# A change to a kernel

A Trainium2 kernel in raw Bass. Each change is traced through the code before it is run; then its result is given, and at the end why.

## The inputs

From the reference program:

~~~python
D_MODEL = 1024
BATCH = 1
SEQ = 256
DEPTH = 2
CHUNK = 128
N_SGU_GROUPS = 8
SGU_WIDTH = D_MODEL
SGU_GROUP = SGU_WIDTH // N_SGU_GROUPS
DIFF_HEAD_DIM = 64
N_DIFF_HEADS = D_MODEL // (2 * DIFF_HEAD_DIM)
DIFF_QK_WIDTH = N_DIFF_HEADS * 2 * DIFF_HEAD_DIM
DIFF_V_WIDTH = N_DIFF_HEADS * 2 * DIFF_HEAD_DIM
Q_BLOCK = 128
ROPE_THETA = 10000.0
N_BRANCH = 2
IN_WIDTH = 2 * SGU_WIDTH + 2 * DIFF_QK_WIDTH + DIFF_V_WIDTH + N_BRANCH * D_MODEL
SPLITS = [SGU_WIDTH, 2 * SGU_WIDTH, 2 * SGU_WIDTH + DIFF_QK_WIDTH,
          2 * SGU_WIDTH + 2 * DIFF_QK_WIDTH,
          2 * SGU_WIDTH + 2 * DIFF_QK_WIDTH + DIFF_V_WIDTH]
D_FF = 2816
ALPHA = (2.0 * DEPTH) ** 0.25
BETA = (8.0 * DEPTH) ** -0.25
LN_EPS = 1e-5
CHUNK_2 = 64
HEAD_DIM = 64
NORM_EPS = 1e-6
D_RWKV = D_MODEL // 2
N_RWKV_HEADS = D_RWKV // HEAD_DIM
D_CONV = D_MODEL // 2
CONV_WIDTH = 31
LORA_DECAY = 64
LORA_ICLR = 64
LORA_GATE = 128
GN_EPS = 1e-5 * HEAD_DIM
CONV_LN_EPS = 1e-5
N_C_LAYERS = DEPTH // 2
def setup_inputs(seed=0):
    out = dict(first_inputs(seed))
    for name, value in second_inputs(seed + 1).items():
        if name != "x":
            out[name + "_2"] = value
    return out
def setup_inputs(seed=0):
    import zlib
    import numpy as np
    out = dict(_drawn_inputs(seed))
    spreads = {}
    factors = {'gate_b': 8.0,
     'sgu_ln_g': 8.0,
     'sgu_ln_b': 8.0,
     'sgu_b': 8.0,
     'diff_ln_g': 8.0,
     'a_lnx_g_2': 4.812,
     'a_lnx_b_2': 3.525,
     'b_ln_g_2': 3.396,
     'b_ln_b_2': 3.613,
     'c_q_norm_g_2': 7.673,
     'c_k_norm_g_2': 8.0}
    for name, (base, spread) in spreads.items():
        noise = np.random.default_rng([zlib.crc32(name.encode()), seed]).standard_normal(out[name].shape)
        drawn = base * np.exp(spread * noise) if base else spread * noise
        out[name] = __import__('jax').numpy.asarray(drawn.astype(out[name].dtype))
    for name, factor in factors.items():
        out[name] = (out[name] * factor).astype(out[name].dtype)
    return out
~~~

## The kernel

This version passes the check below. Parts that the changes do not touch are left out, as marked.

~~~python
import math
from contextlib import ExitStack, contextmanager
import numpy as np
import concourse.bass as bass
import concourse.mybir as mybir
P = 128
T = 256
TB = T // P
D = 1024
KT = D // P
FF = 2816
STEP = 256
STEPS = FF // STEP
DEPTH = 2
HALF = 512
SLOTS = 6
UNIT = 2048
LN_EPS = 1e-5
RMS_EPS = 1e-6
ALPHA = (2.0 * DEPTH) ** 0.25
GROUPS = 8
DHEADS = 8
HD = 64
ROPE_THETA = 10000.0
NEG = -1e30
IN1 = 7168
COL_U, COL_Q, COL_V, COL_G = 0, 2048, 4096, 5120
RH = 8
LORA = 256
RW = 512
# ... lines 31 to 36 stand in the diff
DIFF_GENS = (11, 7)
class Counts:
    def __init__(self, engine, held):
        self.engine, self.held, self.loops = engine, held, []
        self.seen = {n: 1 for n in STARTED}
    def so_far(self, name):
        v = self.seen.get(name, 0)
        for i, per_pass in self.loops:
            if per_pass.get(name, 0):
                v = i * per_pass[name] + v
        return v
    def count(self, name, k=1):
        self.seen[name] = self.seen.get(name, 0) + k
    def next(self, name, k=1):
        self.count(name, k)
        return self.so_far(name)
    def hold(self):
        self.engine.sem_inc(self.held, 1)
    @contextmanager
    def loop(self, n, which):
        per_pass = PER_PASS.get(which, {})
        before = dict(self.seen)
        self.hold()
        with self.engine.Fori(0, n) as i:
            self.loops.append((i, per_pass))
            yield i
            self.loops.pop()
        grew = {k: v - before.get(k, 0) for k, v in self.seen.items() if v != before.get(k, 0)}
        assert grew == per_pass, (which, grew)
        for k, v in grew.items():
            self.seen[k] = before.get(k, 0) + n * v
PER_PASS = {
    "sp ffn": {"lo0": 1, "lo1": 1, "lo2": 1},
    "act ffn": {"ld0": 32, "used0": 1, "ld1": 32, "used1": 1, "ht_tr": 1, "ld2": 16, "used2": 1},
    "dve ffn": {"hi0": 1, "used0": 1, "lo0": 1, "hi1": 1, "used1": 1, "lo1": 1, "h_silu": 2, "ht_hi": 1, "hi2": 1, "used2": 1,
        "lo2": 1},
    "pe ffn": {"lo0": 1, "lo1": 1, "h_ready": 1, "ht_ready": 1, "lo2": 1},
}
USED = ("x", "w_in", "gate_b", "sgu_ln_g", "sgu_ln_b", "sgu_w", "sgu_b", "lam", "diff_ln_g", "w_branch", "w_out",
        "ffn_w1", "ffn_w3", "ffn_w2", "ln_g", "ln_b",
        "norm_gains_2", "ffn_w_gate_2", "ffn_w_up_2", "ffn_w_down_2", "a_w_in_2", "a_shift_mu_2",
        "a_decay_up_2", "a_decay_base_2", "a_iclr_up_2", "a_iclr_base_2", "a_gate_up_2", "a_k_k_2", "a_k_a_2",
        "a_r_k_2", "a_lnx_g_2", "a_lnx_b_2", "b_conv_w_2", "b_conv_b_2", "b_ln_g_2", "b_ln_b_2", "ab_w_out_2",
        "c_w_in_2", "c_forget_bias_2", "c_q_norm_g_2", "c_k_norm_g_2", "c_w_out_2")
def program(nc, a, out):
    f32, f32r, bf16 = mybir.dt.float32, mybir.dt.float32r, mybir.dt.bfloat16
    ACT = mybir.ActivationFunctionType
    ALU = mybir.AluOpType
    X = mybir.AxisListType.X
    ds = bass.ds
    ctx = ExitStack()
    ctx.enter_context(nc.allow_non_contiguous_dma("small parameters"))
    def sb(name, shape, dt=f32):
        return ctx.enter_context(nc.sbuf_tensor(name, shape, dt))
# ... lines 91 to 94 left out
    wh = [sb(f"wh{s}", [P, UNIT], f32r)[:, :] for s in range(4)]
# ... lines 96 to 103 left out
    hTh = [sb("hTh", [P, 2, T], f32r)]
    hTl = [sb("hTl", [P, 2, T], f32r)]
# ... lines 106 to 117 left out
    bank = [ctx.enter_context(nc.psum_tensor(f"bank{i}", [P, HALF], f32)) for i in range(8)]
    def part(at, *shape):
        n = int(np.prod(shape))
# ... lines 121 to 131 left out
    for s, (f_at, h_at, l_at) in enumerate(((4096, 6144, 8192), (0, 10240, 12288)), 4):
        wf.append(part(f_at, UNIT))
        wh.append(over(f"wh{s}", h_at, UNIT)[:, :])
        wl.append(over(f"wl{s}", l_at, UNIT)[:, :])
    hTh.append(over("hTh1", 2048, 2, T))
    hTl.append(over("hTl1", 2560, 2, T))
# ... lines 138 to 171 left out
    new("held", "start_ld", "const_ld", "warm", "zeros", "first_hi", "first_lo", "half", "pre_var", "pre_rstd")
# ... lines 173 to 181 left out
    new("sq", "x_new", "done", "head_var", "head_rstd", "c_ld", "sel_ready", "fsq", "fabs", "fln", "cumT_ready", "eT1_tr", "eT1_ready")
# ... lines 183 to 188 left out
    SEM = {n: ctx.enter_context(nc.semaphore(n)) for n in names}
# ... lines 190 to 210 left out
    convw = part(14848, 4, 32)
    conv_b = part(14336, RW)
    k_grams = [part(at, 4, 2, P) for at in (0, 1024, 4096, 5120)]
    b_grams = [part(at, 4, P) for at in (10240, 10752, 8192, 8704)]
    w_s = part(13312, TB, RW)
    u_s = part(2048, TB, RW)
    y_rwkv = part(6144, TB, RW)
    y_conv = part(7168, TB, RW)
    y_sq = part(9216, TB, RW)
    yflat = y[:, :, :].rearrange("p b n -> p (b n)")
    def two(t):
        return t.rearrange("p (b n) -> p b n", b=TB)
    lora_q, lora_p, lora_m = (two(yflat[:, j * 512:(j + 1) * 512]) for j in range(3))
    loraT = yflat[:, 1536:2048].rearrange("p (w t) -> p w t", w=2)
    gluT = yflat[:, 0:4 * (CONV - 1 + T)].rearrange("p (c t) -> p c t", c=4)
    conv_g = yflat[:, 1152:1152 + RW]
    lora_up = hid[:, :, :].rearrange("p b n -> p (b n)")
    gate_up = sil[:, :, :].rearrange("p b n -> p (b n)")
    lnx_g, lnx_b = lora_up, gate_up
    k_k, k_a = (nc.alloc_sbuf_tensor_at(f"row{j}", [P, RW], f32, offset=hT_at + 4 * RW * j)[:, :] for j in range(2))
    mu_v, r_k = k_k, k_a
    gflat = gains[:, :, :].rearrange("p a n -> p (a n)")
    pair_t, pair_m = gflat[:, 0:P], gflat[:, P:2 * P]
    merge_m = [pair_m] + [gflat[:, (2 + m) * P:(3 + m) * P] for m in range(6)]
    gram_m = gflat[:, 8 * P:10 * P].rearrange("p (w t) -> p w t", w=2)
    cum_in, cum_ex = gflat[:, 10 * P:11 * P], gflat[:, 11 * P:12 * P]
    tot_m = gflat[:, 12 * P:12 * P + 2]
    h_sum, h_rstd, bonus = (gflat[:, 1544 + 16 * j:1560 + 16 * j] for j in range(3))
    tot_s = gflat[:, 1592:1596]
    state = k_k.rearrange("p (q n) -> p q n", q=4)
    N_t, D_t, DT_t, Z_t = ([wf[s][:, g * HALF:(g + 1) * HALF].rearrange("p (a t) -> p a t", a=4) for g in range(4)]
                           for s in (0, 3, 2, 1))
    rows_T = [nc.alloc_sbuf_tensor_at(f"rows_T{b}", [P, 4, 4, P], f32, offset=xT_at + 4 * KT * T * b) for b in range(TB)]
    ROW_A, ROW_R, ROW_B, ROW_K = range(4)
    start_bank, first_dt, z_bank, fill_bank = (1, 3, 4, 5), (6, 7, 4, 5), (1, 3), (0, 2)
    FILLS = [(kind, 4 * b + n if kind == "key" else 2 * b + n) for b in range(TB) for kind, count in (("beta", 2), ("key", 4))
             for n in range(count)]
    def merge_group(i):
        return 2 * (i // 12) + i % 2
    def merge_level(i):
        return i % 12 // 2 + 1
    def heads(t):
        return t.rearrange("p (h n) -> p h n", n=HD)
    def per_head(t):
        return t.rearrange("p (h a) -> p h a", a=1).broadcast_to([P, RH, HD])
    def both(t):
        return t.rearrange("p (a n) -> p a n", a=1).broadcast_to([P, TB, t.shape[1]])
    def four(t):
        return t.rearrange("p (a n) -> p a n", a=1).broadcast_to([P, 4, P])
    fqkT = part(0, 2, 8, T)
    fval = part(4096, TB, D)
    fgate = part(6144, TB, D)
    fsq_k = [fgate[:, b, HALF:D] for b in range(TB)]
    sel = part(12288, FOX, P)
# ... lines 265 to 271 stand in the diff
    fabs = hid.rearrange("p b n -> p (b n)")[0:FOX, 0:T]
# ... lines 273 to 279 stand in the diff
        c = Counts(sp, SEM["held"])
        def load(s, *pieces):
            sp.wait_ge(SEM[f"lo{s}"], c.so_far(f"lo{s}"))
            c.count(f"lo{s}")
            for dst, src in pieces:
                sp.dma_start(dst, src).then_inc(SEM[f"ld{s}"], 16)
        def rows(w):
            return w.rearrange("(k p) n -> p k n", p=P)
        def up_unit(w1, w3, j, s, h):
            dst = wf[s].rearrange("p (k n) -> p k n", k=4)
            load(s, *((dst[:, :, m * STEP:(m + 1) * STEP],
                       rows(w)[:, 4 * h:4 * h + 4, ds(j * STEP, STEP)]) for m, w in enumerate((w1, w3))))
        def up(w1, w3, j, s):
            for h in range(2):
                up_unit(w1, w3, j, s + h, h)
        def down(w2, j, s=2):
            load(s, (wf[s].rearrange("p (k n) -> p k n", k=2), rows(w2[ds(j * STEP, STEP), :])))
        def half_panel(w, col, s, h):
            load(s, (wf[s].rearrange("p (k n) -> p k n", k=4), rows(w)[:, 4 * h:4 * h + 4, ds(col, HALF)]))
        def panel(w, col, pair):
            for h in range(2):
                half_panel(w, col, 2 * pair + h, h)
        def ffn(w1, w3, w2, led=False, next_led=False, first=False):
            if not led:
                up(w1, w3, 0, 4)
            if not next_led:
                up(w1, w3, 1, 0)
            down(w2, 0)
            if first:
                constants_in()
            down(w2, STEPS - 1, 3)
            with c.loop(STEPS - 2, "sp ffn") as j:
                up(w1, w3, j + 2, 0)
                down(w2, j + 1)
        def constants_in():
            for dst, src in ((mhalf[:, :], a["c_mhalf"]), (cs, a["c_rope"]), (tri, a["c_tri"]), (laminit, a["c_laminit"]),
                             (negm_f, a["c_negm"]), (identb_f, a["c_identb"])):
                sp.dma_start(dst, src).then_inc(SEM["const_ld"], 16)
        sp.dma_start(ident[:, :], a["c_ident"]).then_inc(SEM["start_ld"], 16)
        sp.dma_start(x[:, :, :], a["x"][0].rearrange("(b p) n -> p b n", p=P)).then_inc(SEM["start_ld"], 16)
        for n in STARTED:
            sp.sem_inc(SEM[n], 1)
        for l in range(DEPTH):
            w1, w3, w2 = (a[n][l] for n in ("ffn_w1", "ffn_w3", "ffn_w2"))
            w_in, w_br, w_out = (a[n][l] for n in ("w_in", "w_branch", "w_out"))
            ffn(w1[0], w3[0], w2[0], first=l == 0)
            for n, pair in enumerate((2, 0, 1, 0, 1, 0, 1, 0, 1, 0, 1, 0, 1)):
                panel(w_in, n * HALF, pair)
            panel(w_br[0], 0, 0)
            panel(w_in, 13 * HALF, 1)
            panel(w_br[0], HALF, 1)
            for p in range(2):
                panel(w_br[1], p * HALF, p)
            sp.wait_ge(SEM["hb_ready"], c.next("hb_ready", TB))
# ... lines 334 to 364 left out
        load(4, (wf[4][:, 0:KT * FOX].rearrange("p (k n) -> p k n", k=KT), rows(wc)[:, :, 4 * D:4 * D + FOX]))
        for col, pair in ((HALF, 0), (D + HALF, 1), (2 * D + HALF, 0), (3 * D, 0), (3 * D + HALF, 1)):
            panel(wc, col, pair)
# ... lines 368 to 376 left out
    def _(pool):
# ... lines 378 to 425 left out
        copy = pool.tensor_copy
# ... lines 427 to 448 left out
            pool.dma_start(dst, src).then_inc(SEM["ab_ld"], 16)
        pool.wait_ge(SEM["pool"], c.next("pool"))
        def shift(dst, src, got):
            pool.wait_ge(SEM["q_ready"], c.next("q_ready"))
            pool.dma_start(dst[1:P, :, :], src[0:P - 1, :, :]).then_inc(SEM[got], 16)
            pool.dma_start(dst[0:1, 1, :], src[P - 1:P, 0, :]).then_inc(SEM[got], 16)
        shift(lora_p, lora_q, "prev0_ld")
        for dst, src in ((gate_up, a["a_gate_up_2"][0]), (k_a, bcast_row(a["a_k_a_2"], RW)),
                         (iclr_base, bcast_row(a["a_iclr_base_2"], RW))):
            pool.dma_start(dst, src).then_inc(SEM["ab_ld"], 16)
        shift(kp, kq, "prev1_ld")
        for dst, src in ((convw_rows[0:31, :], a["b_conv_w_2"][0]), (convw_rows[31:32, :], a["b_conv_b_2"]),
                         (mu_r, bcast_row(mu[0:1, 0:RW], RW))):
            pool.dma_start(dst, src).then_inc(SEM["ab_ld"], 16)
        pool.wait_ge(SEM["kk_ready"], c.next("kk_ready"))
        pool.dma_start(mu_v, bcast_row(mu[0:1, 2 * RW:3 * RW], RW)).then_inc(SEM["late_ld"], 16)
        power(h_rstd, h_sum, 16, "head_var", "head_rstd")
        pool.wait_ge(SEM["k_new"], c.next("k_new"))
        pool.wait_ge(SEM["g_ready"], c.next("g_ready", TB))
        for dst, src in ((r_k, bcast_row(a["a_r_k_2"].rearrange("o h n -> o (h n)"), RW)),
                         (conv_g, bcast_row(a["b_ln_g_2"], RW)), (conv_b, bcast_row(a["b_ln_b_2"], RW)),
                         (lnx_g, bcast_row(a["a_lnx_g_2"], RW)), (lnx_b, bcast_row(a["a_lnx_b_2"], RW))):
            pool.dma_start(dst, src).then_inc(SEM["late_ld"], 16)
        shift(kp, kq, "prev0_ld")
        def product(dst, s0, s1, op=ALU.mult):
            pool.tensor_tensor(dst, s0, s1, op).then_inc(SEM["made"], 1)
            pool.wait_ge(SEM["made"], c.next("made"))
        shift(kp, kq, "prev1_ld")
        pool.wait_ge(SEM["late_ld"], c.next("late_ld", 16 * 6))
        pool.wait_ge(SEM["rk_ready"], c.next("rk_ready"))
        product(r_t, r_t, k_new)
        pool.tensor_tensor(r_t, r_t, both(r_k), ALU.mult).then_inc(SEM["rk_made"], 1)
        pool.wait_ge(SEM["bonus_done"], c.next("bonus_done"))
        for b in range(TB):
            product(heads(r_t[:, b, :]), heads(rv_t[:, b, :]), per_head(bonus[:, 8 * b:8 * b + 8]))
        product(r_t, r_t, both(lnx_b), ALU.add)
        product(r_t, r_t, g_t)
        pool.tensor_tensor(g_t, g_t, both(lnx_g), ALU.mult).then_inc(SEM["post_made"], 1)
        power(h_rstd[:, 0:8], h_sum[:, 0:8], 8, "head_var", "head_rstd")
        for b in range(TB):
            norm(b)
        power(h_rstd[:, 8:16], h_sum[:, 8:16], 8, "head_var", "head_rstd")
        pool.wait_ge(SEM["ya_ready"], c.next("ya_ready", TB))
        two_norms(0, 3, 0, 4)
        two_norms(0, 5, 1, 0)
        loads = [(fbias, a["c_forget_bias_2"].rearrange("o d -> d o")), (ones_c, a["c_ones"][0:FOX, 0:1])]
        for w, n in enumerate(("c_q_norm_g_2", "c_k_norm_g_2")):
            for m in range(2):
                loads.append((qk_gain[m * HD:(m + 1) * HD, w:w + 1], a[n].rearrange("o d -> d o")))
        for dst, src in loads:
            pool.dma_start(dst, src).then_inc(SEM["c_ld"], 16)
        two_norms(1, 1, 1, 2)
        def head_norms():
# ... lines 502 to 512 stand in the diff
        gains_load(g2[1, 5:6, :], g2[1, 5:6, :])
        for b in range(TB):
            norm(b)
    @block.scalar
    def _(act):
        c = Counts(act, SEM["held"])
        def prep(s, dmas=1):
            act.wait_ge(SEM[f"ld{s}"], c.next(f"ld{s}", 16 * dmas))
            act.wait_ge(SEM[f"used{s}"], c.so_far(f"used{s}"))
            c.count(f"used{s}")
            act.activation(wh[s], wf[s], ACT.Copy).then_inc(SEM[f"hi{s}"], 1)
        def take_x(b, banks=(6, 7)):
            for r in range(2):
                act.wait_ge(SEM["tr"], c.next("tr"))
                act.activation(xTh[:, 4 * r:4 * r + 4, b * P:(b + 1) * P],
                               bank[banks[r]][:, :].rearrange("p (k t) -> p k t", k=4), ACT.Copy).then_inc(SEM["xt_hi"], 1)
        def silu(b, bk):
            act.activation(sil[:, b, :], bank[bk][:, 0:STEP], ACT.Silu).then_inc(SEM["h_silu"], 1)
        def first_up(b, bk):
            act.wait_ge(SEM["up"], c.next("up"))
            silu(b, bk)
        def take_hidden(b, i):
            act.wait_ge(SEM["ht_tr"], c.next("ht_tr"))
            act.activation(hTh[i][:, :, b * P:(b + 1) * P],
                           bank[6][:, :].rearrange("p (k t) -> p k t", k=2)[:, :, b * P:(b + 1) * P], ACT.Copy)\
               .then_inc(SEM["ht_hi"], 1)
        def square_sum(b):
            if b == 0:
                act.wait_ge(SEM["half"], c.next("half"))
            else:
                act.wait_ge(SEM["used3"], c.so_far("used3"))
            for h in range(2):
                act.activation(y[:, b, h * HALF:(h + 1) * HALF], bank[2 * b + h][:, :], ACT.Square,
                               accum_out=ssq[:, 2 * b + h:2 * b + h + 1]).then_inc(SEM["sq"], 1)
        def new_square_sum(b):
            act.wait_ge(SEM["x_new"], c.next("x_new"))
            act.activation(y[:, b, :], x[:, b, :], ACT.Square, accum_out=ssq[:, 2 * b:2 * b + 1]).then_inc(SEM["sq"], 1)
        LN, RMS, LN_RMS = (False, False), (True, True), (False, True)
        def skewed_head(before):
            if before[0]:
                square_sum(1)
            prep(1, 2)
            prep(2)
            if before[1]:
                new_square_sum(1)
            first_up(0, 4)
            take_hidden(0, 1)
            first_up(0, 5)
            take_x(1)
            take_hidden(0, 0)
            act.wait_ge(SEM["used5"], c.so_far("used5"))
            silu(1, 4)
            take_hidden(1, 1)
# ... lines 566 to 571 left out
        def take_both(i):
            act.wait_ge(SEM["ht_tr"], c.next("ht_tr"))
            act.activation(hTh[i][:, :, :], bank[6][:, :].rearrange("p (k t) -> p k t", k=2), ACT.Copy)               .then_inc(SEM["ht_hi"], 1)
        def first_head():
# ... lines 576 to 581 left out
            act.activation(wh[4][:, 0:half], wf[4][:, 0:half], ACT.Copy).then_inc(SEM["first_hi"], 1)
            act.activation(wh[4][:, half:UNIT], wf[4][:, half:UNIT], ACT.Copy).then_inc(SEM["hi4"], 1)
# ... lines 584 to 599 left out
        def ffn(before, after):
# ... lines 601 to 605 left out
            with c.loop(STEPS - 3, "act ffn"):
# ... lines 607 to 612 left out
                act.activation(hTh[0][:, :, :], bank[6][:, :].rearrange("p (k t) -> p k t", k=2), ACT.Copy)\
# ... lines 614 to 659 left out
        def preps(pair):
            prep(2 * pair)
            prep(2 * pair + 1)
# ... lines 663 to 868 left out
        def norm_in(s, at, half, squares=fsq):
# ... lines 870 to 907 left out
        act.activation(wh[4][:, 0:KT * FOX], wf[4][:, 0:KT * FOX], ACT.Copy).then_inc(SEM["hi4"], 1)
# ... lines 909 to 965 left out
    def _(dve):
        c = Counts(dve, SEM["held"])
        def low(s):
# ... lines 969 to 971 left out
            dve.tensor_tensor(wl[s], wf[s], wh[s].bitcast(f32), ALU.subtract).then_inc(SEM[f"lo{s}"], 1)
        def lows(pair):
            low(2 * pair)
            low(2 * pair + 1)
        def settle(ins):
            ins.then_inc(SEM["dve"], 1)
            dve.wait_ge(SEM["dve"], c.next("dve"))
# ... lines 979 to 987 left out
        def take_hidden(b, i):
            dve.wait_ge(SEM["ht_hi"], c.next("ht_hi"))
            at = slice(b * P, (b + 1) * P)
            dve.tensor_tensor(hTl[i][:, :, at], bank[6][:, :].rearrange("p (k t) -> p k t", k=2)[:, :, at],
                              hTh[i][:, :, at].bitcast(f32), ALU.subtract).then_inc(SEM["ht_ready"], 1)
# ... lines 993 to 997 left out
        def moments(src, b):
            for h in range(2):
                ins = dve.bn_stats(stats[:, h, :], src[:, b, h * HALF:(h + 1) * HALF])
            settle(ins)
            c.hold()
            settle(dve.bn_aggr(mv[:, b, :], stats[:, :, :].rearrange("p a b -> p (a b)")))
            dve.tensor_scalar(ve[:, b:b + 1], mv[:, b, 1:2], LN_EPS, None, ALU.add).then_inc(SEM["var"], 1)
        def normalise(dst, src, gb, b, to):
            settle(dve.scalar_tensor_tensor(src[:, b, :], src[:, b, :], mv[:, b, 0:1], gb[:, 0, :], ALU.subtract, ALU.mult))
# ... lines 1007 to 1020 left out
        class LayerNorm:
            def __init__(self, then_rms=False):
                self.then_rms, self.last, self.to_rms = then_rms, False, then_rms
            def variance(self, b):
# ... lines 1025 to 1028 left out
                settle(ins)
# ... lines 1030 to 1039 left out
        class RmsNorm:
            def __init__(self, factor, last=False):
                self.factor, self.last, self.to_rms = factor, last, not last
            def variance(self, b):
# ... lines 1044 to 1046 left out
                settle(dve.tensor_tensor(ssq[:, 2 * b:2 * b + 1], ssq[:, 2 * b:2 * b + 1], ssq[:, 2 * b + 1:2 * b + 2], ALU.add))
                dve.tensor_scalar(ve[:, b:b + 1], ssq[:, 2 * b:2 * b + 1], 1.0 / (D * self.factor ** 2),
                                  RMS_EPS / self.factor ** 2, ALU.mult, ALU.add).then_inc(SEM["var"], 1)
            def scaled(self, b):
# ... lines 1051 to 1056 left out
                settle(ins)
# ... lines 1058 to 1064 left out
        def take_both(i):
            dve.wait_ge(SEM["ht_hi"], c.next("ht_hi"))
            dve.tensor_tensor(hTl[i][:, :, :], bank[6][:, :].rearrange("p (k t) -> p k t", k=2),
                              hTh[i][:, :, :].bitcast(f32), ALU.subtract).then_inc(SEM["ht_ready"], 1)
        def first_head(half):
# ... lines 1070 to 1072 left out
            dve.tensor_tensor(wl[4][:, 0:cols], wf[4][:, 0:cols], wh[4][:, 0:cols].bitcast(f32), ALU.subtract)\
# ... lines 1074 to 1077 left out
            dve.tensor_tensor(wl[4][:, cols:UNIT], wf[4][:, cols:UNIT], wh[4][:, cols:UNIT].bitcast(f32), ALU.subtract)\
# ... lines 1079 to 1117 left out
        def ffn(before, after, half, first=False):
# ... lines 1119 to 1123 left out
            with c.loop(STEPS - 3, "dve ffn"):
# ... lines 1125 to 1130 left out
                dve.tensor_tensor(hTl[0][:, :, :], bank[6][:, :].rearrange("p (k t) -> p k t", k=2),
                                  hTh[0][:, :, :].bitcast(f32), ALU.subtract).then_inc(SEM["ht_ready"], 1)
# ... lines 1133 to 1164 left out
        dve.memset(sil[:, 0, 0:P], 0.0).then_inc(SEM["zeros"], 1)
        for l in range(DEPTH):
# ... lines 1167 to 1186 left out
            settle(dve.tensor_tensor(lam4[:, :, 0, :], lam4[:, :, 0, :], lam4[:, :, 1, :], ALU.mult))
            dve.tensor_reduce(lam_c[:, 0:2], lam4[:, :, 0, :], X, ALU.add).then_inc(SEM["lam_s"], 1)
            for n in range(4):
                p, at = n % 2, 1 - n % 2
                dve.wait_ge(SEM[f"used{2 * at + 1}"], c.so_far(f"used{2 * at + 1}"))
                for b in range(TB):
                    src = bank[2 * b + at][:, :].rearrange("p (h m d) -> p h m d", m=2, d=HD // 2)
                    r2 = rope2.rearrange("p (h m d) -> p h m d", m=2, d=HD // 2)
                    cos = cs[:, 0:1, b, :].broadcast_to([P, 8, HD])
# ... lines 1196 to 1198 left out
                    for m in range(2):
                        ins = dve.tensor_tensor(r2[:, :, m, :], src[:, :, 1 - m, :],
                                                sin[:, :, m, :].broadcast_to([P, 8, HD // 2]), ALU.mult)
# ... lines 1202 to 1204 left out
                    else:
                        settle(ins)
# ... lines 1207 to 1210 left out
            settle(dve.tensor_tensor(lam_c[:, 2:3], lam_c[:, 1:2], lam_c[:, 0:1], ALU.subtract))
            settle(dve.tensor_tensor(lam_c[:, 2:3], lam_c[:, 2:3], laminit[:, l, 0:1], ALU.subtract))
            for r in range(2):
                dve.wait_ge(SEM["sgw_tr"], c.next("sgw_tr"))
                dve.tensor_tensor(sgu_wT[:, 4 * r:4 * r + 4, :], bank[4 + r][:, :].rearrange("p (g t) -> p g t", g=4),
                                  tri[:, :].rearrange("p (a t) -> p a t", a=1).broadcast_to([P, 4, P]), ALU.mult)\
# ... lines 1217 to 1237 left out
            def combine():
                dve.wait_ge(SEM["e_ready"], c.next("e_ready", 4))
                settle(dve.reciprocal(att[:, 8:12], att[:, 4:8]))
                settle(dve.tensor_scalar(att[:, 9:12:2], att[:, 9:12:2], lam_c[:, 2:3], None, ALU.mult))
                dve.tensor_scalar(e_t[:, 1, 0:P], e_t[:, 1, 0:P], att[:, 9:10], None, ALU.mult)
                settle(dve.tensor_scalar(e_t[:, 1, P:P + T], e_t[:, 1, P:P + T], att[:, 11:12], None, ALU.mult))
# ... lines 1244 to 1272 left out
            settle(dve.tensor_scalar(orstd, orstd, laminit[:, l, 1:2], None, ALU.mult))
            dve.wait_ge(SEM["o_out"], c.next("o_out", 8))
            yh = y[:, :, :].rearrange("p b (h e) -> p (b h) e", e=P)
            def heads_out(b):
                hs = slice(8 * b, 8 * b + 8)
                settle(dve.tensor_tensor(yh[:, hs, :], yh[:, hs, :],
                                         orstd[:, hs].rearrange("p (h a) -> p h a", a=1).broadcast_to([P, 8, P]), ALU.mult))
                dve.tensor_tensor(yh[:, hs, :], yh[:, hs, :], dgain.rearrange("p (a e) -> p a e", a=1).broadcast_to([P, 8, P]),
                                  ALU.mult).then_inc(SEM["hb_ready"], 1)
            def gate_out(br, p, b):
# ... lines 1283 to 1291 left out
                else:
                    settle(ins)
# ... lines 1294 to 1336 left out
        def unmixed(dst, mu, at, s=None):
# ... lines 1338 to 1355 left out
        settle(mixed_in(k_new, kp, "prev1_ld"))
# ... lines 1357 to 1360 left out
        settle(dve.tensor_reduce(h_sum, kq.rearrange("p b (h n) -> p (b h) n", n=HD), X, ALU.add))
# ... lines 1362 to 1372 left out
        settle(dve.tensor_tensor(kk_h, kk_h, h_rstd.rearrange("p (h a) -> p h a", a=1).broadcast_to([P, 16, HD]), ALU.mult))
# ... lines 1374 to 1384 left out
        settle(dve.scalar_tensor_tensor(kq, beta, -1.0, both(k_a), ALU.add, ALU.mult))
# ... lines 1386 to 1390 left out
        settle(dve.scalar_tensor_tensor(beta, beta, -1.0, kappa, ALU.mult, ALU.mult))
# ... lines 1392 to 1397 left out
        settle(mixed_in(r_t, kp, "prev0_ld"))
# ... lines 1399 to 1431 left out
        def take_gram(f):
# ... lines 1433 to 1435 left out
            if kind == "key":
                dve.tensor_tensor(k_grams[n // 2][:, 2 * (n % 2):2 * (n % 2) + 2, :, :],
                                  o.rearrange("p (a w t) -> p a w t", a=2, w=2),
                                  gram_m.rearrange("p (a w) t -> p a w t", a=1).broadcast_to([P, 2, 2, P]), ALU.mult)\
# ... lines 1440 to 1443 left out
        def centred(b):
            dve.wait_ge(SEM["y_mm"], c.next("y_mm"))
            s, o = h_sum[:, 8 * b:8 * b + 8], bank[2 + b][:, :]
            settle(dve.tensor_reduce(s, heads(o), X, ALU.add))
            settle(dve.tensor_scalar(s, s, -1.0 / HD, None, ALU.mult))
            dve.tensor_tensor(heads(y_rwkv[:, b, :]), heads(o), per_head(s), ALU.add).then_inc(SEM["yc_ready"], 1)
        def first_state():
# ... lines 1451 to 1454 left out
            for o in range(2):
                f = slice(o * HD, (o + 1) * HD)
                ins = dve.scalar_tensor_tensor(state[f, :, f], bank[0][f, 0:256].rearrange("p (q n) -> p q n", q=4),
                                               1.0 / small_scale, tot_s[f, :].rearrange("p (q a) -> p q a", a=1).broadcast_to([HD, 4, HD]),
# ... lines 1459 to 1489 left out
        def spread(b):
            dve.wait_ge(SEM["yc_sq"], c.next("yc_sq"))
            s = h_sum[:, 8 * b:8 * b + 8]
            settle(dve.tensor_reduce(s, heads(y_sq[:, b, :]), X, ALU.add))
            dve.tensor_scalar(s, s, 1.0 / HD, GN_EPS, ALU.mult, ALU.add).then_inc(SEM["head_var"], 1)
        def gated_y(b):
            t = y_rwkv[:, b, :]
            dve.wait_ge(SEM["head_rstd"], c.next("head_rstd"))
            settle(dve.tensor_tensor(heads(t), heads(t), per_head(h_rstd[:, 8 * b:8 * b + 8]), ALU.mult))
            settle(dve.tensor_tensor(t, t, g_t[:, b, :], ALU.mult))
            dve.tensor_tensor(t, t, r_t[:, b, :], ALU.add).then_inc(SEM["ya_ready"], 1)
        def conv_stats(b):
            settle(dve.bn_stats(stats[:, 0, :], bank[6 + b][:, :]))
            c.hold()
            settle(dve.bn_aggr(mv[:, b, :], stats[:, 0, :]))
            dve.tensor_scalar(ve[:, b:b + 1], mv[:, b, 1:2], LN_EPS, None, ALU.add).then_inc(SEM["var"], 1)
            settle(dve.scalar_tensor_tensor(y_conv[:, b, :], bank[6 + b][:, :], mv[:, b, 0:1], conv_g, ALU.subtract, ALU.mult))
# ... lines 1507 to 1540 left out
        def head_squares(squares=fsq):
            for b in range(TB):
                dve.wait_ge(SEM["fsq"], c.next("fsq"))
                settle(dve.tensor_reduce(fss[:, b, :], squares[b].rearrange("p (h d) -> p h d", d=HD), X, ALU.add))
                dve.tensor_scalar(fss[:, b, :], fss[:, b, :], 1.0 / HD, RMS_EPS, ALU.mult, ALU.add).then_inc(SEM["head_var"], 1)
        def scale_heads(half):
            for b in range(TB):
                dve.wait_ge(SEM["head_rstd"], c.next("head_rstd"))
                t = y[:, b, half * HALF:(half + 1) * HALF].rearrange("p (h d) -> p h d", d=HD)
                dve.tensor_tensor(t, t, frs[:, b, :].rearrange("p (h a) -> p h a", a=1).broadcast_to([P, 8, HD]), ALU.mult)\
                   .then_inc(SEM["rope"], 1)
        def norm_heads(half):
            head_squares()
            scale_heads(half)
        def half_x(b, r, bk):
            dve.wait_ge(SEM["xt_hi"], c.next("xt_hi"))
            at = slice(4 * r, 4 * r + 4), slice(b * P, (b + 1) * P)
            dve.tensor_tensor(xTl[:, at[0], at[1]], bank[bk][:, :].rearrange("p (k t) -> p k t", k=4),
                              xTh[:, at[0], at[1]].bitcast(f32), ALU.subtract).then_inc(SEM["xt_ready"], 1)
        def maxima(h):
            q = h % 2
            dve.wait_ge(SEM[f"s_ready{q}"], c.next(f"s_ready{q}"))
            for j in range(4):
                at = slice(0, P) if j < 2 else slice(P, P + T)
                ins = dve.tensor_reduce(fatt[q][:, j:j + 1], bank[score_banks[q][j % 2]][:, at], X, ALU.max, negate=True)
            ins.then_inc(SEM["smax"], 1)
        def inverses(h):
            dve.wait_ge(SEM["e_ready"], c.next("e_ready", 4))
            settle(dve.reciprocal(fatt[h % 2][:, 8:12], fatt[h % 2][:, 4:8]))
        def take_turned():
            dve.wait_ge(SEM["eT1_tr"], c.next("eT1_tr"))
            dve.tensor_copy(feT[:, 1, :, :], bank[7][:, 0:384].rearrange("p (k t) -> p k t", k=3)).then_inc(SEM["eT1_ready"], 1)
        def take_output(h):
            dve.wait_ge(SEM["o_ready"], c.next("o_ready"))
            dve.tensor_tensor(y[:, :, h * P:(h + 1) * P].rearrange("p b (m e) -> p b m e", m=2),
                              bank[6][:, 0:T].rearrange("p (b m e) -> p b m e", b=TB, m=2),
                              fatt[h % 2][:, 8:12].rearrange("p (b m a) -> p b m a", b=TB, a=1).broadcast_to([P, TB, 2, HD]),
                              ALU.mult).then_inc(SEM["o_out"], 1)
            c.count("o_out")
        def gate_outputs(half):
            dve.wait_ge(SEM["gen0"], c.next("gen0"))
            dve.wait_ge(SEM["o_out"], c.so_far("o_out"))
            at = slice(half * HALF, (half + 1) * HALF)
            for b in range(TB):
                dve.tensor_tensor(y[:, b, at], y[:, b, at], fgate[:, b, at], ALU.mult).then_inc(SEM["hb_ready"], 1)
        head_squares()
        c.count("gen1")
        dve.wait_ge(SEM["hi4"], c.next("hi4"))
        c.count("used4")
        at = slice(0, KT * FOX)
        dve.tensor_tensor(wl[4][:, at], wf[4][:, at], wh[4][:, at].bitcast(f32), ALU.subtract).then_inc(SEM["lo4"], 1)
        scale_heads(0)
        head_squares(fsq_k)
        scale_heads(1)
        c.count("gen0")
        dve.wait_ge(SEM["c_ld"], c.next("c_ld", 16 * 7))
        settle(dve.tensor_scalar(qk_gain[:, 0:1], qk_gain[:, 0:1], HD ** -0.5, None, ALU.mult))
        dve.wait_ge(SEM["used4"], c.so_far("used4"))
        dve.tensor_scalar(flog, bank[1][0:FOX, 0:T], fbias, None, ALU.add).then_inc(SEM["gen1"], 1)
        dve.wait_ge(SEM["gen1"], c.next("gen1"))
        dve.scalar_tensor_tensor(fabs, flog, -1.0, flog, ALU.mult, ALU.max).then_inc(SEM["fabs"], 1)
        lows(0)
# ... lines 1603 to 1608 stand in the diff
        c.count("gen0")
        lows(1)
        maxima(0)
        low(0)
        inverses(0)
        c.count("gen0")
        norm_heads(1)
        maxima(1)
        take_turned()
        low(1)
        inverses(1)
        take_output(0)
        maxima(2)
        take_turned()
        low(2)
        inverses(2)
        take_output(1)
        c.count("gen0")
        norm_heads(1)
        maxima(3)
        take_turned()
        low(3)
        low(0)
        inverses(3)
        take_output(2)
        c.count("gen0")
        maxima(4)
        take_turned()
        low(1)
        inverses(4)
        take_output(3)
        maxima(5)
        take_turned()
        low(0)
        inverses(5)
        take_output(4)
        maxima(6)
        take_turned()
        gate_outputs(0)
        low(1)
        inverses(6)
        take_output(5)
        maxima(7)
        take_turned()
        low(2)
        inverses(7)
        take_output(6)
        half_x(0, 0, 4)
        half_x(1, 0, 5)
        take_turned()
        take_output(7)
        gate_outputs(1)
        low(3)
        half_x(0, 1, 7)
# ... lines 1663 to 1676 left out
    def _(pe):
# ... lines 1678 to 1682 left out
        def tile(s, k, q, b, o):
            r = slice(q * HALF, (q + 1) * HALF)
            t = slice(b * P, (b + 1) * P)
            return three(o, xTh[:, k, t], xTl[:, k, t], wh[s][:, r], wl[s][:, r], k == 0, k == KT - 1)
        def unit(s, h, b, o, tiles=(0, 1, 2, 3)):
# ... lines 1688 to 1700 left out
        def free(at, taken=True):
# ... lines 1702 to 1706 left out
        def panel(pair, at):
            free(at)
            for h in range(2):
                whole_unit(2 * pair + h, h, outs(at))
# ... lines 1711 to 1726 left out
        def down(s, i, b, ks, first=False, last=False):
            t = slice(b * P, (b + 1) * P)
            for k in ks:
                for n in range(2):
                    r = slice(k * D + n * HALF, k * D + (n + 1) * HALF)
                    ins = three(bank[2 * b + n][:, :], hTh[i][:, k, t], hTl[i][:, k, t], wh[s][:, r], wl[s][:, r],
# ... lines 1733 to 1863 left out
        pe.wait_ge(SEM["zeros"], c.next("zeros"))
# ... lines 1865 to 2013 left out
        for k in range(KT):
            for b in range(TB):
                t = slice(b * P, (b + 1) * P)
                r = slice(k * 256, (k + 1) * 256)
                ins = three(bank[2 * b][:, 0:256], xTh[:, k, t], xTl[:, k, t], wh[0][:, r], wl[0][:, r], k == 0, k == KT - 1)
# ... lines 2019 to 2027 left out
        for at, m in ((6, cum_in), (4, cum_ex)):
# ... lines 2029 to 2045 left out
        def turn_rows(g, pair, bk):
            for i in range(2):
                q = 2 * (g % 2) + i
                for w, t in enumerate(pair):
# ... lines 2050 to 2194 left out
        def turn_half(src, bk):
            for q in range(4):
                ins = pe.transpose(bank[bk][:, q * P:(q + 1) * P], src[:, q * P:(q + 1) * P], ident[:, :])
            ins.then_inc(SEM["tr"], 1)
        def part_unit(s, h, b, bk, start, stop):
            if b == 0:
                pe.wait_ge(SEM[f"lo{s}"], c.next(f"lo{s}"))
            t = slice(b * P, (b + 1) * P)
            for q in range(4):
                k = 4 * h + q
                r = slice(q * HALF, (q + 1) * HALF)
                ins = three(bank[bk][:, :], xTh[:, k, t], xTl[:, k, t], wh[s][:, r], wl[s][:, r], start and q == 0, stop and q == 3)
            if b:
                ins.then_inc(SEM[f"used{s}"], 1)
            return ins
        busy(14, 1, ident[:, :])
        pe.wait_ge(SEM["yb_ready"], c.next("yb_ready"))
        turn_half(y_conv[:, 0, :], 6)
        busy(4, 1, ident[:, :])
        pe.wait_ge(SEM["ya_ready"], c.next("ya_ready"))
        turn_half(y_rwkv[:, 0, :], 4)
        x_in()
        part_unit(1, 1, 0, 0, True, False)
        pe.wait_ge(SEM["yb_ready"], c.next("yb_ready"))
        turn_half(y_conv[:, 1, :], 7)
        part_unit(2, 1, 0, 1, True, False)
        pe.wait_ge(SEM["ya_ready"], c.next("ya_ready"))
        turn_half(y_rwkv[:, 1, :], 5)
        x_in()
        x_in()
        part_unit(0, 0, 0, 0, False, True)
        part_unit(3, 0, 0, 1, False, True).then_inc(SEM["half"], 1)
        part_unit(1, 1, 1, 2, True, False)
        pe.wait_ge(SEM["yc_ready"], c.next("yc_ready", TB))
        part_unit(2, 1, 1, 3, True, False)
        x_in()
        part_unit(0, 0, 1, 2, False, True)
        turn(0, y, "x_ready")
        part_unit(3, 0, 1, 3, False, True)
        ffn(y, "x_ready", y)
        ffn(y, "x_ready", y)
        into_mixer(y)
        def turn_heads(half, banks=(6, 7)):
            for b in range(TB):
                pe.wait_ge(SEM["rope"], c.next("rope"))
                for q in range(4):
                    ins = pe.transpose(bank[banks[b]][:, q * P:(q + 1) * P],
                                       y[:, b, half * HALF + q * P:half * HALF + (q + 1) * P], ident[:, :])
                ins.then_inc(SEM["rope_tr"], 1)
        def heads_in():
            pe.wait_ge(SEM["qk_ready"], c.next("qk_ready", 2))
        def scores(h):
            q = h % 2
            for at, t, n in ((0, slice(0, P), P), (P, slice(P, T), T)):
# ... lines 2249 to 2256 stand in the diff
                for m in range(2):
                    ins = pe.matmul(o[m][:, n - P:n], identb, negm, start=False, stop=True)
            ins.then_inc(SEM[f"s_ready{q}"], 1)
        def turn_pairs():
            pe.wait_ge(SEM["e_ready"], c.next("e_ready", 4))
            pe.wait_ge(SEM["o_out"], c.so_far("o_out"))
            c.count("o_out")
            for m, bk, to in ((1, 7, "eT1_tr"), (0, 6, "a_tr")):
                for j in range(3):
                    ins = pe.transpose(bank[bk][:, j * P:(j + 1) * P], fe_t[:, m, j * P:(j + 1) * P], ident[:, :])
                ins.then_inc(SEM[to], 1)
        def outputs(h):
            pe.wait_ge(SEM["aT_ready"], c.next("aT_ready"))
            pe.wait_ge(SEM["eT1_ready"], c.next("eT1_ready"))
            for b in range(TB):
                for m in range(2):
                    o = bank[6][:, (2 * b + m) * HD:(2 * b + m + 1) * HD]
                    for j in range(b + 1):
                        ins = pe.matmul(o, feT[:, m, b + j, :], fval[:, j, h * P + m * HD:h * P + (m + 1) * HD],
                                        start=(j == 0), stop=(j == b))
            ins.then_inc(SEM["o_ready"], 1)
        def half_turn(b, r, bk):
            pe.wait_ge(SEM["hb_ready"], c.next("hb_ready"))
            for q in range(4):
                k = 4 * r + q
                ins = pe.transpose(bank[bk][:, q * P:(q + 1) * P], y[:, b, k * P:(k + 1) * P], ident[:, :])
            ins.then_inc(SEM["tr"], 1)
        free(1)
        pe.wait_ge(SEM["lo4"], c.next("lo4"))
        for k in range(KT):
            r = slice(k * FOX, (k + 1) * FOX)
            ins = three(bank[1][0:FOX, 0:T], wh[4][:, r], wl[4][:, r], xTh[:, k, :], xTl[:, k, :], k == 0, k == KT - 1)
        ins.then_inc(SEM["used4"], 1)
        free(0)
        whole_unit(2, 0, outs(0))
        turn_heads(0)
        whole_unit(3, 1, outs(0))
        heads_in()
        turn_heads(1)
        pe.wait_ge(SEM["gen1"], c.so_far("gen1"))
        free(0)
        whole_unit(0, 0, outs(0))
        heads_in()
        pe.wait_ge(SEM["cumT_ready"], c.next("cumT_ready"))
        pe.wait_ge(SEM["sel_ready"], c.next("sel_ready"))
        scores(0)
        whole_unit(1, 1, outs(0))
        scores(1)
        turn_pairs()
        free(0)
        whole_unit(2, 0, outs(0))
        outputs(0)
        scores(2)
# ... lines 2310 to 2328 left out
        turn_pairs()
        whole_unit(1, 1, outs(0))
        outputs(4)
        scores(6)
        turn_pairs()
        free(0)
        whole_unit(2, 0, outs(0))
        outputs(5)
        scores(7)
        turn_pairs()
        whole_unit(3, 1, outs(0))
        outputs(6)
        half_turn(0, 0, 4)
        half_turn(1, 0, 5)
        turn_pairs()
        x_in()
        unit(0, 0, 0, bank[1][:, :])
        outputs(7)
        free(0, False)
        unit(2, 0, 0, bank[0][:, :])
        half_turn(0, 1, 7)
        half_turn(1, 1, 6)
        for _ in range(2):
            x_in()
        unit(1, 1, 0, bank[1][:, :])
        unit(3, 1, 0, bank[0][:, :]).then_inc(SEM["half"], 1)
        x_in()
        unit(0, 0, 1, bank[3][:, :])
        unit(2, 0, 1, bank[2][:, :])
        unit(1, 1, 1, bank[3][:, :])
        turn(0, y, "x_ready")
        unit(3, 1, 1, bank[2][:, :])
        ffn(y, "x_ready", None)
    ctx.close()
def constants():
    f = np.float32
    def bf16(t):
        return (t.astype(f).view(np.uint32) >> 16).astype(np.uint16).view(f)
    pos = np.arange(T, dtype=f)
    inv = (f(ROPE_THETA) ** (-np.arange(0, HD, 2, dtype=f) / f(HD))).astype(f)
    ang = pos[:, None] * inv[None, :]
    cos, sin = np.cos(ang).astype(f), np.sin(ang).astype(f)
    rope = np.stack([np.concatenate([cos, cos], 1), np.concatenate([-sin, sin], 1)])
    r = np.arange(P)
    lam = np.array([0.8 - 0.6 * math.exp(-0.3 * l) for l in range(DEPTH)])
    before, up_to = r[:, None] < r[None, :], r[:, None] <= r[None, :]
    first = r[:, None] < HD
    masks = []
    for m in range(7):
        n = 1 << m
        merged = (r[:, None] // (2 * n) == r[None, :] // (2 * n)) & (r[:, None] // n % 2 == 1) & (r[None, :] // n % 2 == 0)
        masks.append((merged | (r[:, None] == r[None, :])).astype(f))
    masks = [masks[0].T] + masks + [2.0 ** 40 * before, 2.0 ** 40 * up_to, up_to.astype(f) - first, before.astype(f) - first,
# ... lines 2382 to 2388 stand in the diff
        "c_rope": np.ascontiguousarray(rope.reshape(2, TB, P, HD).transpose(2, 0, 1, 3)),
        "c_tri": (r[:, None] <= r[None, :]).astype(f),
        "c_laminit": np.ascontiguousarray(np.broadcast_to(np.stack([lam, 1 - lam], 1).astype(f), (P, DEPTH, 2))),
        "c_negm": bf16(np.concatenate([np.zeros((P, P)), np.where(r[None, :] <= r[:, None], 0, NEG)], 1)),
        "c_identb": bf16(np.eye(P)),
    }
def kernel(**inputs):
    import concourse.bacc as bacc
    from concourse.bass_utils import run_bass_kernel_spmd
    nc = bacc.Bacc("TRN2", target_bir_lowering=False, num_devices=1)
    arrays = {n: np.ascontiguousarray(v) for n, v in inputs.items() if n in USED}
    arrays.update(constants())
    f32 = mybir.dt.float32
    a = {n: nc.dram_tensor(f"in_{n}", v.shape, f32, kind="ExternalInput").ap() for n, v in arrays.items()}
    out = nc.dram_tensor("out", (1, T, D), f32, kind="ExternalOutput").ap()
    program(nc, a, out)
    got = run_bass_kernel_spmd(nc, [{f"in_{n}": v for n, v in arrays.items()}], core_ids=[0])
    return got.results[0]["out"]
~~~

## The check

Each version is built for the chip and then run in the instruction-level simulator with its race detector on. The run must end, and the outputs must be finite and agree with the reference within bounds. A version can fail by a data race, a semaphore race, a deadlock, NaN or inf, wrong values, a read of memory that it has not written, or a refusal by the build. The simulator fills memory that was never written with NaN and refuses most reads of bytes that still belong to an earlier tile.

## Change 1, to the kernel above

~~~diff
--- before.py
+++ after.py
@@ -31,6 +31,7 @@
 CONV = 31
 GN_EPS = 1e-5 * HD
 FOX = 16
+SEL = P
 DECAY = -math.exp(-0.5)
 STARTED = [f"{n}{s}" for n in ("lo", "used") for s in range(SLOTS)] + [
     "gen0", "gen1", "s_ready0", "s_ready1", "a_ready", "a_tr", "o_out"]
@@ -265,7 +266,8 @@
     fe_t = part(12288, 2, 384)
     feT = part(13056, 2, 3, P)
     fatt = [part(13824 + 16 * q, 16) for q in range(2)]
-    cumh, cuml = hTh[0][0:FOX, 0, :], hTl[0][0:FOX, 0, :]
+    cum = hTh[0][0:SEL, 0, :]
+    cumh, cuml = hTh[0][0:FOX, 0, :], hTh[0][32:32 + FOX, 0, :]
     fbias = part(14368, 1)[0:FOX, :]
     ones_c = part(14400, 1)[0:FOX, :]
     flog = part(14576, T)[0:FOX, :]
@@ -273,7 +275,7 @@
     qk_gain = part(14448, 2)
     fss = part(14832, TB, 8)
     frs = part(14848, TB, 8)
-    selr = wh[5][0:FOX, :].rearrange("p (a t) -> p a t", a=FOX)
+    selr = wh[5][0:SEL, :].rearrange("p (a t) -> p a t", a=FOX)
     fsq = (rope1, rope2)
     @block.sync
     def _(sp):
@@ -502,11 +504,11 @@
             for b in range(TB):
                 power(frs[:, b, :], fss[:, b, :], 8, "head_var", "head_rstd")
         pool.wait_ge(SEM["used5"], c.next("used5", 3))
-        pool.dma_start(sel[0:FOX, :, :], a["c_sel"]).then_inc(SEM["c_ld"], 16)
+        pool.dma_start(sel[0:SEL, :, :], a["c_sel"]).then_inc(SEM["c_ld"], 16)
         head_norms()
         head_norms()
         pool.wait_ge(SEM["c_ld"], c.next("c_ld", 16 * 7))
-        copy(selr, sel[0:FOX, :, :]).then_inc(SEM["sel_ready"], 1)
+        copy(selr, sel[0:SEL, :, :]).then_inc(SEM["sel_ready"], 1)
         head_norms()
         head_norms()
         two_norms(1, 3, 1, 4)
@@ -1603,6 +1605,7 @@
         dve.wait_ge(SEM["fln"], c.next("fln"))
         settle(dve.scalar_tensor_tensor(flog, flog, 0.0, fabs, ALU.min, ALU.subtract))
         settle(dve.tensor_tensor_scan(fabs, ones_c.broadcast_to([FOX, T]), flog, 0.0, ALU.mult, ALU.add))
+        settle(dve.memset(cum.bitcast(f32), 0.0))
         settle(dve.tensor_scalar(cumh, fabs, -1.0, None, ALU.mult))
         dve.scalar_tensor_tensor(cuml, fabs, -1.0, cumh.bitcast(f32), ALU.mult, ALU.subtract)\
            .then_inc(SEM["cumT_ready"], 1)
@@ -2249,8 +2252,7 @@
                 o = [bank[score_banks[q][m]][:, at:at + n] for m in range(2)]
                 for m in range(2):
                     pair = selr[:, 2 * h + m, :]
-                    pe.matmul(o[m], pair, cumh[:, 0:n], start=True, stop=False)
-                    pe.matmul(o[m], pair, cuml[:, 0:n], start=False, stop=False)
+                    pe.matmul(o[m], pair, cum[:, 0:n], start=True, stop=False)
                 for m in range(2):
                     f = slice(m * HD, (m + 1) * HD)
                     pe.matmul(o[m], fqkT[f, 0, h, t], fqkT[f, 1, h, 0:n], start=False, stop=False)
@@ -2382,7 +2384,8 @@
                                     ~first, first]
     return {
         "c_masks": np.concatenate([np.asarray(m, f) for m in masks], 1),
-        "c_sel": np.broadcast_to(np.eye(FOX, dtype=f)[:, :, None], (FOX, FOX, P)).copy(),
+        "c_sel": np.broadcast_to(((r[:, None] < 48) & (r[:, None] // 16 != 1) & (r[:, None] % 16 == r[None, 0:FOX])).astype(f)
+                                 [:, :, None], (SEL, FOX, P)).copy(),
         "c_ones": np.ones((P, P), f),
         "c_ident": np.eye(P, dtype=f),
         "c_mhalf": np.concatenate([np.full((P, P), -0.5, f), np.full((P, 1), HD ** -0.5, f)], 1),
~~~

### Trace

1. The diff, hunk by hunk.
- Hunk 1 adds `SEL = P`, which is 128.
- Hunk 2 adds `cum = hTh[0][0:SEL, 0, :]`, a float32r view [128, 256], and moves `cuml` from `hTl[0][0:16]` to `hTh[0][32:48, 0, :]`. `cumh` stays at `hTh[0][0:16, 0, :]`.
- Hunk 3 widens `selr` to `wh[5][0:128, :]`, float32r [128, 16, 128].
- Hunk 4 widens the GpSimd DMA into `sel` and the GpSimd copy `selr <- sel` to 128 partitions. The semaphores `c_ld` and `sel_ready` keep their counts.
- Hunk 5 adds a VectorE `memset(cum.bitcast(f32), 0.0)` inside `settle`, before the writes of `cumh` and `cuml`.
- Hunk 6 replaces two score matmuls with K=16 by one with K=128 on `cum[:, 0:n]`, into `bank[score_banks[q][m]]`.
- Hunk 7 makes `c_sel` [128, 16, 128].

2. Values of `c_sel`. The condition is `r < 48`, `r // 16 != 1` and `r % 16 == a`. Rows 0 to 15 and 32 to 47 pass; rows 16 to 31 and 48 to 127 are zero. Shapes: [128,1] & [128,1] & [128,16] gives [128,16], then `[:, :, None]` broadcasts to (128, 16, 128). For h=0, m=0, `pair = selr[:, 0, :]` has ones on rows 0 and 32. For h=3, m=1, a=7, rows 7 and 39. For h=7, m=1, a=15, rows 15 and 47. The matmul yields `cum[a] + cum[32+a]`, which is `cumh[a] + cuml[a]`, the sum the two old matmuls built. The other rows of `cum` hold the memset's zeros, so no NaN enters through 0 times garbage.

3. Semaphore counts. The DMA is still one `then_inc(SEM["c_ld"], 16)`: six loads (two, plus 2×2 for `qk_gain`) and `sel` make 7, matching `16 * 7`. The added `settle` increments `dve` and waits on `c.next("dve")` on the same engine, so that counter stays consistent. The removed matmul carried no wait and no increment; `s_ready{q}` still rides on the last `identb`/`negm` matmul.

4. PSUM flags. The first matmul into each `o[m]` keeps `start=True`. For `at=0` it covers columns 0:128, for `at=128` columns 128:384 of the same bank, and the first group has ended with `stop=True` before the second opens. The output partitions stay 128, since `pair` has 128 columns. Nothing about the written-bits moves.

5. Does the wider `sel` DMA overlap live bytes? `sel = part(12288, FOX, P)` spans elements 12288 to 14336. `wl[5]` lies at `l_at` 12288 for 2048 elements, the same range, on all 128 partitions. The DMA follows `pool.wait_ge(SEM["used5"], c.next("used5", 3))`, which closes the TensorE reads of slot 5 on every partition, not only the first 16. `fe_t` (12288), `feT` (13056) and `fatt` (13824) also lie inside `sel`. `fatt` is written by `maxima` after `s_ready`, which follows `pe.wait_ge(SEM["sel_ready"], ...)`; `sel_ready` fires when the copy has read `sel`. The writers of `fe_t` and of `feT[:, 0]` are in left-out ScalarE lines; they consume scores, so they sit behind the same chain as far as the dataflow shows. `fbias` at 14368 and `conv_b` at 14336 start past the end.

6. The wider copy into `selr`. `wh[5]` lies at 10240 to 12288. The copy comes after the `used5` wait and after `c_ld` reaches 112, so the full DMA has landed. Source and destination use the same partitions, so each GpSimd core reads only its own 16, written by DMA and not by another core. Every byte of `selr` that TensorE reads is written by this copy, in float32r dtype. `fval` (4096 to 6144), `fgate` (6144 to 8192) and `fqkT` (0 to 4096) are clear of it.

7. Does the memset race earlier readers of `hTh[0]`? The last readers are the `down` matmuls of the preceding feed-forward block and VectorE's own subtract into `hTl[0]`. VectorE has since waited on `used4`, which is incremented on the last forget-gate matmul, later in TensorE order. The Trainium skill, TensorE page, states that matmuls complete in program order, so the earlier reads of all 128 partitions are done. The memset's neighbours: `settle` on the scan before, its own `settle` after, so `cumh` is written only after the zeros land. `cuml` follows `settle(cumh)`, and `cumT_ready` rides on it. TensorE waits on `cumT_ready` before `scores(0)`. The ordering holds.

8. Later overwrite of `hTh[0]`. ScalarE's `take_hidden` waits on `ht_tr`, incremented by a TensorE transpose issued after `scores(7)`. That orders the overwrite behind the last read of `cum`, for partitions 16 to 127 as for 0 to 15.

9. Legality of `cuml` as an output. The instruction is `scalar_tensor_tensor(cuml, fabs, -1.0, cumh.bitcast(f32), ...)`. Both SBUF inputs start at partition 0; the output now starts at partition 32 and covers 16 partitions. The Trainium skill, VectorE page, says the back end compares start partitions of the inputs only, and the hang clause needs two inputs in different quadrants; neither applies. Its held model tracks the output's start quadrant separately from the inputs', so a differing output quadrant is a form that model describes. Partition 32 is quadrant-aligned, and the choice of 32 over 16 fits that. The Trainium skill does not say outright that a 16-partition write may move from quadrant 0 to quadrant 1 for this opcode; this stays a small open risk.

10. Dtype of the memset against the matmul. `cum` belongs to `sb("hTh", [P, 2, T], f32r)` and is read by `pe.matmul` as float32r, against float32r `selr`. Every other printed writer of a float32r matmul operand writes it under the float32r name: `act.activation(wh[s], ...)`, `dve.tensor_tensor(wl[s], ...)`, `tensor_scalar(cumh, ...)`, `copy(selr, ...)`. `.bitcast(f32)` appears in the printed code only on reads. The memset is the first printed writer through a float32 view, and its bytes on rows 16 to 31 and 48 to 127 reach the matmul with no later float32r write. The Trainium skill, DMA page, says a float32r destination always casts, so float32r is a rounded format produced on write, not a relabelling of float32. The whole hi/lo scheme of the kernel rests on that rounding at the producer. A producer with float32 output feeding a float32r matmul breaks that pairing; zero is numerically harmless, but a build check goes by dtype, not by value. Whether the build enforces it is not stated on any skill page.

11. Precision. The hi and lo parts are both still written as float32r and summed in fp32 PSUM, with weights of exactly 1 and 0, so values should match the old path.

12. Weighing. Counts, PSUM flags, ordering and arithmetic close in steps 2 to 8 and 11. Two build-time risks remain. The first is the float32-typed memset feeding the float32r matmul, a departure visible in the printed lines and independent of schedule. The second is the quadrant-shifted output of `cuml`, which is aligned and probably accepted. Either would be met before simulation starts. If both are accepted, the run should end with correct values. The forecast leans to a refusal at build over the memset's output dtype.

Verdict before the run: the build refuses it (chance of passing: 42 in 100).

### Result

The version passed the check. It also gave the right result on a Trainium2 chip.

## Why change 1 passed

A near version failed with a data race:

~~~text
PsumBankConflict: PSUM bank conflict (core 0): PE WRITE(bank5) and the earlier PE WRITE(bank5) both use PSUM bank 5, partitions 0-31, and nothing orders them: the earlier instruction is PE instruction #9552 and engine PE is only synchronized with PE instructions through #9526. PSUM collision: two Tensor Engine matmuls from different row tiles (stationary operands at SBUF partitions 0 and 64, tiling mode 64x128) write the same PSUM bank quadrant (partitions 0-127 and 0-127) without ordering. The PE array runs different row tiles of one tiling mode concurrently; on trn2 this is NRT error 1004 (PSUM_COLLISION) at 4 or more fp32 columns per matmul and silently wrong sums at 1-2 columns.
[cut]
~~~

From that version to this one:

~~~diff
--- before.py
+++ after.py
@@ -32,5 +32,5 @@
 GN_EPS = 1e-5 * HD
 FOX = 16
-SEL = 48
+SEL = P
 DECAY = -math.exp(-0.5)
 STARTED = [f"{n}{s}" for n in ("lo", "used") for s in range(SLOTS)] + [
@@ -268,5 +268,5 @@
     fatt = [part(13824 + 16 * q, 16) for q in range(2)]
     cum = hTh[0][0:SEL, 0, :]
-    cumh, cuml = hTh[0][0:FOX, 0, :], hTh[0][SEL - FOX:SEL, 0, :]
+    cumh, cuml = hTh[0][0:FOX, 0, :], hTh[0][32:32 + FOX, 0, :]
     fbias = part(14368, 1)[0:FOX, :]
     ones_c = part(14400, 1)[0:FOX, :]
@@ -2385,5 +2385,5 @@
     return {
         "c_masks": np.concatenate([np.asarray(m, f) for m in masks], 1),
-        "c_sel": np.broadcast_to(np.concatenate([np.eye(FOX, dtype=f), np.zeros((SEL - 2 * FOX, FOX), f), np.eye(FOX, dtype=f)])
+        "c_sel": np.broadcast_to(((r[:, None] < 48) & (r[:, None] // 16 != 1) & (r[:, None] % 16 == r[None, 0:FOX])).astype(f)
                                  [:, :, None], (SEL, FOX, P)).copy(),
         "c_ones": np.ones((P, P), f),
~~~

The weak point is the row tile of the merged matmul `pe.matmul(o[m], pair, cum[:, 0:n], start=True, stop=False)`. It is followed, with no wait, by `pe.matmul(o[m], fqkT[f, 0, h, t], ...)` into the same bank, with `f` 64 partitions wide, starting at 0 for m=0 and at 64 for m=1.

The rule is in the Trainium skill, "PSUM — Partial Sum Buffer": two TensorE writes from different row tiles of one tiling mode must not share a bank quadrant unordered. The message agrees, down to error 1004 at 4 or more columns.

With `SEL = 48`, `pair` has 48 rows from partition 0. The message names mode 64x128 and stationary operands at partitions 0 and 64. The pair is likely the selector matmul into `o[1]` and the m=1 `fqkT` matmul; `score_banks` is not printed, so bank 5 cannot be matched. Program order did not help, because row tiles run concurrently.

`SEL = P` closes this. A 128-row `pair` fills the whole array and is no tile of the 64-row mode. The extra rows add nothing: `c_sel` is zero outside rows 0 to 15 and 32 to 47, and the memset zeroes `cum`. The original kernel has the same `fqkT` lines; its 16-row selector likely ran in a smaller tiling mode. The near version on the chip: not run.

The trace in hindsight. Step 10 went wrong. It says "a build check goes by dtype, not by value", and step 12 still ranked it first. The DMA sentence it cites decides which queue may issue a casting DMA. The passing version has this memset, and also the `cuml` output at partition 32 doubted in step 9. Both built and gave the right result on the chip.

Step 4 missed the real risk. It checked flags and columns and closed with "Nothing about the written-bits moves", but never asked what the change from 16 to 128 rows does beside `f = slice(m * HD, (m + 1) * HD)`, printed in the same hunk and writing the same `o[m]`. That check would have closed on `SEL = P`. The counts, offsets and shapes in steps 2 to 6 recount correctly.

To carry over. When a change alters the contraction rows of a matmul, list the row count and start partition of the other matmuls into the same PSUM bank quadrant, and check that no two are different row tiles of one tiling mode without a wait or an explicit drain. A refusal forecast needs a stated rule for that engine and operand, not one carried over from DMA.
